# A change to a kernel

A Trainium2 kernel in raw Bass. Each change is traced through the code before it is run; then its result is given, and at the end why.

## The inputs

From the reference program:

~~~python
D_MODEL = 1024
BATCH = 1
SEQ = 256
DEPTH = 2
GRID_W = 64
CTX_LEN = 256
EPS = 1e-6
N_MOD = 6
MLA_HEADS = 4
Q_LORA = 256
KV_LORA = 128
QK_NOPE = 64
QK_ROPE = 32
V_HEAD = 64
MLA_WIDTH = MLA_HEADS * V_HEAD
MLA_SCALE = (QK_NOPE + QK_ROPE) ** -0.5
ROPE_THETA = 10000.0
Q_BLOCK = 128
SC_WIDTH = 256
SC_KERNEL = 3
SSD_HEADS = 8
SSD_HEAD_DIM = 64
SSD_WIDTH = SSD_HEADS * SSD_HEAD_DIM
SSD_GROUPS = 2
SSD_STATE = 64
SSD_CONV = 3
SSD_CHUNK = 128
SSD_GN = SSD_GROUPS * SSD_STATE
SSD_XBC = SSD_WIDTH + 2 * SSD_GN
D_MIX = MLA_WIDTH + SC_WIDTH + SSD_WIDTH
IN_MLA = Q_LORA + KV_LORA + QK_ROPE
IN_SC = 3 * SC_WIDTH
IN_SSD = SSD_WIDTH + SSD_XBC + 2 * SSD_HEADS
D_IN = IN_MLA + IN_SC + IN_SSD
D_FF = 4 * D_MODEL
HEAD_DIM = 64
PLE_DIM = 256
BLOCK = 128
N_MIXERS = 3
LN_EPS = 1e-5
DEEPNORM_ALPHA = (2 * DEPTH) ** 0.25
DEEPNORM_BETA = (8 * DEPTH) ** -0.25
A_GROUPS = ((128, 1), (512, 4), (2048, 16))
A_HEADS = D_MODEL // HEAD_DIM
A_WIDTH = A_HEADS * HEAD_DIM
def setup_inputs(seed=0):
    out = dict(first_inputs(seed))
    for name, value in second_inputs(seed + 1).items():
        if name != "x":
            out[name + "_2"] = value
    return out
def setup_inputs(seed=0):
    import zlib
    import numpy as np
    out = dict(_drawn_inputs(seed))
    spreads = {}
    factors = {'ctx': 4.209,
     'mla_q_norm': 8.0,
     'w_uq': 3.072,
     'mla_kv_norm': 8.0,
     'ssd_conv_b': 8.0,
     'ssd_d': 30.777,
     'b_sinks_2': 8.0,
     'ssd_a_log': 7.032,
     'ssd_dt_bias': 2.987,
     'ssd_norm': 3.229}
    for name, (base, spread) in spreads.items():
        noise = np.random.default_rng([zlib.crc32(name.encode()), seed]).standard_normal(out[name].shape)
        drawn = base * np.exp(spread * noise) if base else spread * noise
        out[name] = jnp.asarray(drawn.astype(out[name].dtype))
    for name, factor in factors.items():
        out[name] = (out[name] * factor).astype(out[name].dtype)
    return out
~~~

## The kernel

This version passes the check below. Parts that the changes do not touch are left out, as marked.

~~~python
import math
import numpy as np
import concourse.bass as bass
from concourse import mybir
F32 = mybir.dt.float32
F32R = mybir.dt.float32r
ALU = mybir.AluOpType
ACT = mybir.ActivationFunctionType
AX = mybir.AxisListType
P = 128
D = 1024
KC = D // P
SEQ = 256
# ... lines 14 to 26 left out
CHUNKS = T // P
# ... lines 28 to 31 left out
HEAD = 64
HEADS = 16
SCALE = HEAD ** -0.5
RAW_SLOTS, HALF_SLOTS = 3, 4
# ... lines 36 to 58 left out
    inv = np.float32(10000.0) ** (-np.arange(0, half, 2, dtype=np.float32) / np.float32(half))
# ... lines 60 to 98 left out
    newest = [None]
    def tick(self, *keys):
        self.n += 1
        Signal.newest[0] = self
        for k in keys:
            self.mine[k] = self.n
        return self.sem, 1
    def at(self, key):
        return self.counts[key] if self.counts is not None else 1
class Waits:
    def __init__(self, engine):
        self.engine, self.reached = engine, {}
    def wait_ge(self, signal, value):
        if value > self.reached.get(signal.name, 0):
            self.reached[signal.name] = value
            self.engine.wait_ge(signal.sem, value)
class Unit:
    def __init__(self, kind, loads, n, key, id, blocks, x, t=None):
        self.kind, self.loads, self.n, self.key, self.id = kind, loads, n, key, id
# ... lines 118 to 120 left out
def build(nc, A, out, counts):
# ... lines 122 to 152 left out
    s_e2 = signal("e2")
# ... lines 154 to 202 left out
    s_mx2 = signal("mx2")
    s_norm_sum = signal("norm_sum")
    s_o2 = signal("o2")
# ... lines 206 to 208 left out
    s_p2 = signal("p2")
# ... lines 210 to 218 left out
    s_parts_y2 = signal("parts_y2")
    s_pj = signal("pj")
    s_pt2 = signal("pt2")
# ... lines 222 to 224 left out
    s_rope2 = signal("rope2")
    s_rs = signal("rs")
    s_s2 = signal("s2")
# ... lines 228 to 244 left out
    s_t2 = signal("t2")
    s_u_out = signal("u_out")
    s_v2 = signal("v2")
# ... lines 248 to 263 left out
    s_y2_hi = signal("y2_hi")
    s_y_copy = signal("y_copy")
    s_ya = signal("ya")
    s_yh = signal("yh")
    s_z2 = signal("z2")
    base = (nc.sbuf_base + 63) // 64 * 64
    end = nc.sbuf_usable_end
    where = {"at": base}
    def at(name, shape, offset, dt=F32):
        return nc.alloc_sbuf_tensor_at(name, shape, dt, offset=offset).ap()
    def size(shape):
        return (int(np.prod(shape[1:])) * 4 + 31) // 32 * 32
    def place(name, shape, dt=F32):
# ... lines 277 to 280 left out
    def region(start, items):
        made = []
        for name, shape, *dt in items:
            made.append(at(name, shape, start, *dt))
            start += size(shape)
        assert start <= end, (items[-1][0], start, end)
        return made, start
    raw = [place(f"raw{i}", [P, 8 * UNIT_COLS]) for i in range(RAW_SLOTS)]
    weights_at = where["at"]
# ... lines 290 to 292 left out
    wlo = [place(f"wlo{i}", [P, HALF], F32R) for i in range(HALF_SLOTS)]
    XT = place("XT", [P, KC, T])
# ... lines 295 to 300 stand in the diff
    last = place("last_sb", [P, 2, P])
    sel_r = at("sel_r", [P, 16, P], where["at"], F32R)
# ... lines 303 to 316 left out
    sinks = place("sinks_sb", [P, HEADS])
    sinks8 = place("sinks8_sb", [P, HEADS])
    eps_c = place("eps_c", [P, 2])
    small = place("small", [P, 64])
# ... lines 321 to 344 left out
    (QC, CK, KR, GC, GB, CV0, CV1), o = region(U0, [("QC", [P, 2, T]), ("CK", [P, T]), ("KR", [P, T]), ("GC", [P, 2, T]), ("GB", [P, 2, T]), ("CV0", [P, T]), ("CV1", [P, T])])
    (XP0, XP1, TP), o = region(o, [("XP0", [P, 2, 258]), ("XP1", [P, 2, 258]), ("TP", [P, 2, 2, 258])])
    (Sin, ST, XTK), o = region(U0, [("Sin", [P, 4, 512]), ("ST", [P, 4, 512]), ("XTK", [P, 4, 640])])
    SQS, RSS = XC[:, 0:4, :], XC[:, 4:6, :]
    CST = at("CST", [P, T], R5 + 10 * size([P, T]), F32R)
    (FH, FL), _ = region(R5, [("FH", [P, KC, T], F32R), ("FL", [P, KC, T], F32R)])
    HX, HXL = (at(n, [P, KC, SEQ], phase(o, 192), F32R) for n, o in (("HX", R3), ("HXL", R3 + size([P, KC, T]))))
    FX, FXL = (at(n, [P, KC, SEQ], phase(o, 192), F32R) for n, o in (("FX", R5), ("FXL", R5 + size([P, KC, T]))))
    (R320, R321, FQ0, FQ1), _ = region(R5 + 2 * size([P, KC, T]), [(n, [P, T]) for n in ("R320", "R321", "FQ0", "FQ1")])
    XP, CV, PR, PT = [XP0, XP1], [CV0, CV1], [[PR0, PR1], [PR2, PR3]], [PT0, PT1]
    MM_, Ce, ec, Bd = [M0, M1], [Ce0, Ce1], [ec0, ec1], [[Bd0, Bd1], [E00, E01], [E10, E11], [M0, M1]]
# ... lines 356 to 363 stand in the diff
    S0 = o
    (AQ0, AQ1, AK0, AK1, AV0, AV1), o = region(o, [(n, [P, 3, 2, SEQ]) for n in ("AQ0", "AQ1", "AK0", "AK1", "AV0", "AV1")])
    (V32, PJ, SQ8, YO0, YO1), _ = region(S0, [("V32", [P, KC, SEQ]), ("PJ", [P, KC, SEQ]), ("SQ8", [P, KC, SEQ])] + [(f"YO{i}", [P, D]) for i in (0, 1)])
    YO = [YO0, YO1]
    SH, RR, YA, AP_, AZ, AQ, AK, AV = [SH0, SH1], [RR0, RR1], [YA0, YA1], [AP0, AP1], [AZ0, AZ1], [AQ0, AQ1], [AK0, AK1], [AV0, AV1]
# ... lines 369 to 375 stand in the diff
    rope_in = nc.alloc_semaphore("rope_in")
    x_in = nc.alloc_semaphore("x_in")
# ... lines 378 to 382 left out
    units, steps = [], []
    def fm(w, rows, col, n, blocks, kind, key, x, t, between=None):
        src = w[rows:rows + D, col:col + n].rearrange("(k p) n -> p k n", p=P)
# ... lines 386 to 394 left out
    def proj_unit(i, part, between=None):
# ... lines 396 to 482 left out
        steps.append(("mod_fuse", l, "g2"))
        steps.append(("post", l, "ffn"))
# ... lines 485 to 497 stand in the diff
            for hq in range(4):
# ... lines 499 to 523 stand in the diff
        proj_unit(i, 1)
        steps.append(("ln", i))
# ... lines 526 to 533 left out
    for n, u in enumerate(split_units):
# ... lines 535 to 539 left out
    mods = [u.key for u in units if u.kind == "mod"]
# ... lines 541 to 549 stand in the diff
    def segs(t):
        return [(s, slice(SEQ * s, SEQ * s + SEQ)) for s in (0, 1) if t[0] <= SEQ * s < t[1]]
# ... lines 552 to 561 left out
    def parts(kind, l, which=None):
# ... lines 563 to 565 left out
    def part(i, kind, l, which, k, t):
        pair, t0 = parts(kind, l, which)
        return pair[i][:, k, t.start - t0:t.stop - t0]
    def hi_part(*where_):
        return part(0, *where_)
    def lo_part(*where_):
        return part(1, *where_)
    def x_parts(u):
        kind = u.x[0]
        if kind in ("h", "y", "f"):
            return parts(kind, *(u.x[1:] if kind == "h" else u.x[1:2]))
# ... lines 577 to 582 stand in the diff
    ctx_block = block.__enter__()
    @ctx_block.sync
    def _(engine):
        sp = Waits(engine)
        def load(dst, src, s):
            nc.sync.dma_start(dst, src).then_inc(s, 16)
        load(ident, A["k_ident"], vec_in)
        for name, (r, m) in VEC2.items():
            src = {"c": A["c"][0], "c_ctx": A["c_ctx"]}.get(name)
            if src is None:
                src = A[name[:4] + "_2"][int(name[-1])]
# ... lines 594 to 600 left out
        def constant_tables():
# ... lines 602 to 611 left out
            nc.sync.dma_start(sinks, A["b_sinks_2"][0].partition_broadcast(P)).then_inc(consts_in, 16)
# ... lines 613 to 615 left out
        for u in units:
# ... lines 617 to 621 left out
            if u.id >= RAW_SLOTS:
                before = units[u.id - RAW_SLOTS]
# ... lines 624 to 627 left out
            for off, width, src in u.loads:
                dst = raw[u.id % RAW_SLOTS][:, off:off + width].rearrange("p (k n) -> p k n", n=u.n)
# ... lines 630 to 644 left out
    def _(engine):
        pe = Waits(engine)
        readers = [()] * 8
        def acquire(b, *read_by):
            for signal, key in readers[b]:
                pe.wait_ge(signal, signal.at(key))
            readers[b] = read_by
            return banks[b]
# ... lines 653 to 767 left out
        def total(summed, key, src, n, ready, ready_key, read_by):
# ... lines 769 to 879 left out
        def ssd_head(l, h):
            cc = range(CHUNKS) if l == 0 else range(2, 4)
# ... lines 882 to 911 left out
        def norm_sum(l, which):
            t = ALL if which == "mix" else t_of(l)
            b = acquire(7, (s_inv, ("n", l, which)))
            for k in range(KC):
                pe.wait_ge(s_sq, s_sq.at(("n", l, which, k)))
                nc.tensor.matmul(b[:, 0:t[1] - t[0]], ones, SQ[k % 2][:, t[0]:t[1]], start=k == 0, stop=k == KC - 1)\
                    .then_inc(*s_norm_sum.tick(("n", l, which, k), *([("n", l, which)] if k == KC - 1 else [])))
# ... lines 919 to 980 stand in the diff
            b = acquire(7, (s_inv, ("ln", i)))
# ... lines 982 to 985 left out
        def p_split(i):
            engine.wait_ge(masks_in, 64)
            b = acquire(6, (s_p_lo, i))
# ... lines 989 to 1001 left out
        for st in steps:
# ... lines 1003 to 1038 left out
                ssd_state(*args)
            elif kind == "ssd_head":
# ... lines 1041 to 1056 stand in the diff
                ln_sum(*args)
            elif kind == "ln":
# ... lines 1059 to 1062 left out
    def _(engine):
        act = Waits(engine)
        f = nc.scalar.activation
        Signal.newest[0] = None
# ... lines 1067 to 1079 left out
        late = []
        def run_late():
            while late:
                late.pop(0)()
                act.wait_ge(*so_far())
        def bank(u, bi):
            act.wait_ge(s_gemm, s_gemm.at(("blk", u.id, bi)))
            return banks[bank_of[(u.id, bi)]]
        def square_y(l, which, m):
# ... lines 1089 to 1095 left out
            f(SQ[m % 2][:, t[0]:t[1]], YM[:, m, t[0]:t[1]], ACT.Square, scale=2 * D ** -0.5).then_inc(*s_sq.tick(("p", l, which, m)))
        xp_turn = [0]
        sh_turn = [0]
        def unit(u):
# ... lines 1100 to 1114 left out
            elif kind == "win":
                l, part = u.key
                if part == "val":
                    return
                for bi, (c0, m) in enumerate(u.blocks):
                    b = bank(u, bi)
                    t = u.t[bi]
                    ps = b[0:m, 0:t[1] - t[0]]
# ... lines 1123 to 1127 left out
                    elif part in ("q", "gc", "gb"):
                        dst = {"q": QC, "gc": GC, "gb": GB}[part]
# ... lines 1130 to 1171 left out
            elif kind in ("aq", "ak") or kind == "bkv":
                for bi in ((0, 1) if kind != "bkv" else (0,)):
                    b = bank(u, bi)
                    key = u.key + ((kind, bi) if kind != "bkv" else ("kb", 0))
                    if sh_turn[0] >= 2:
                        act.wait_ge(s_rope2, s_rope2.at(("n", sh_turn[0] - 2)))
# ... lines 1178 to 1182 left out
                if kind == "bkv":
                    for tt in (0, 1):
                        b = bank(u, 1)
                        b = banks[bank_of[(u.id, 1 + tt)]]
                        src = b[:, 0:P].rearrange("p (h d) -> p h d", h=2)
                        for dup in (0, 1):
                            ins = f(AV[0][:, 0:2, tt, 64 * dup:64 * dup + 64], src, ACT.Copy)
                        ins.then_inc(*s_vb2.tick(tt))
# ... lines 1191 to 1203 stand in the diff
                i, part = u.key
                for n in range(4):
                    if n == 2:
                        splits(u.halves_next)
                    m = 4 * part + n
                    f(PJ[:, m, :], bank(u, n)[:, 0:SEQ], ACT.Copy).then_inc(*s_pj.tick((i, m)))
                splits(u.halves_ahead)
            elif kind == "gate":
                i, j = u.key
                for bi in (0, 1):
# ... lines 1214 to 1216 left out
                    f(SH[m % 2], bank(u, bi)[:, 0:SEQ], ACT.Sigmoid).then_inc(*s_sg.tick(u.key + (bi,)))
                    if i == 0:
                        def part(m=m):
                            act.wait_ge(s_x2_new, s_x2_new.at((0, m)))
                            f(parts2("x2", 1)[0][:, m, :], XT[:, m, SEQ:T], ACT.Copy).then_inc(*s_x2_hi.tick((1, m)))
# ... lines 1222 to 1224 left out
        def rows(i):
            n = VEC_ROWS if i < 2 else VEC2_ROWS
            act.wait_ge(s_init_t, s_init_t.at(("vec", i)))
            f(VT[i][:, 0:n], banks[bank_of[("vec", i)]][:, 0:n], ACT.Copy).then_inc(*s_vt.tick(i))
        def init_x():
            run_late()
            for k in range(KC):
                act.wait_ge(s_init_t, s_init_t.at(("x", k)))
                f(XT[:, k, :], banks[bank_of[("x", k)]], ACT.Copy).then_inc(*s_xt.tick(k))
        def silu_c():
# ... lines 1235 to 1238 left out
            f(cs[:, :, 0:2], cs32.rearrange("p c k -> p k c"), ACT.Copy).then_inc(*s_cs.tick(0))
        def half_root(summed, key, src, dst, eps):
            act.wait_ge(summed, summed.at(key))
            f(dst, src, ACT.Abs_reciprocal_sqrt, bias=eps_c[:, eps:eps + 1]).then_inc(*s_rs.tick(key))
# ... lines 1243 to 1301 left out
        def mla_att(att, i):
# ... lines 1303 to 1310 left out
            if i < len(att):
                nk = T if att[i][2] else SEQ
                for j in (0, 1):
                    act.wait_ge(s_mla_mx, s_mla_mx.at((att[i], j)))
                    c = 8 * (i % 2)
                    f(PR[i % 2][j][:, 0:nk], banks[3 + j][:, 0:nk], ACT.Exp, bias=small[:, c + 2 + j:c + 3 + j], scale=MLA_SCALE,
                      accum_out=small[:, c + 4 + j:c + 5 + j]).then_inc(*s_mla_e.tick((att[i], j)))
# ... lines 1318 to 1337 left out
        def ssd_g(l):
# ... lines 1339 to 1343 left out
            for g in (0, 1):
                act.wait_ge(s_ssd_gt, s_ssd_gt.at((l, g)))
                f(GT[:, g, :], banks[5 + 2 * g], ACT.Copy).then_inc(*s_gt.tick((l, g)))
        def ssd_state(l, c):
            act.wait_ge(s_ssd_st, s_ssd_st.at((l, c, 1)))
            f(ST[:, c, :], banks[3 + c % 2], ACT.Copy).then_inc(*s_st.tick((l, c)))
        def ssd_head(l, h):
            cc = range(CHUNKS) if l == 0 else range(2, 4)
            t0 = cc[0] * P
            if h < SSD_HEADS:
# ... lines 1354 to 1356 left out
                for d in (0, 1):
                    r = slice(64 * d, 64 * d + 64)
                    act.wait_ge(s_ssd_row, s_ssd_row.at((l, h, d)))
                    f(ec[h % 2][r, t0:T], banks[3 + d][r, 0:T - t0], ACT.Exp).then_inc(*s_ecs.tick((l, h, d)))
# ... lines 1361 to 1367 left out
        def ssd_out(l):
# ... lines 1369 to 1371 left out
            for k in range(4):
                f(hi_part("y", l, None, k, sl), YM[:, k, sl], ACT.Copy).then_inc(*s_yh.tick((l, k)))
            for j in range(4):
                act.wait_ge(s_gz, s_gz.at((l, j)))
                f(SQS[:, j, sl], YM[:, 4 + j, sl], ACT.Square, scale=2 * 256 ** -0.5).then_inc(*s_ssd_sq.tick((l, j)))
            for g in (0, 1):
                half_root(s_ssd_sum, ("ssd", l, g), banks[3 + g][:, 0:t[1] - t[0]], RSS[:, g, sl], 0)
        def y_split(l):
            t = t_of(l)
            sl = slice(t[0], t[1])
# ... lines 1382 to 1416 stand in the diff
            act.wait_ge(*so_far())
            if kind == "unit":
# ... lines 1419 to 1433 left out
            elif kind == "consts":
                engine.wait_ge(consts_in, 16 * CONSTS)
                f(sel_r[0:48], sel[0:48], ACT.Copy).then_inc(*s_sel.tick(0))
# ... lines 1437 to 1463 left out
                y_split(*args)
            elif kind == "split2":
# ... lines 1466 to 1479 stand in the diff
                f(PH, banks[6].rearrange("p (k t) -> p k t", k=2), ACT.Copy).then_inc(*s_p_hi.tick(i))
            elif kind == "ln_sum":
                i = args[0]
                act.wait_ge(s_ln_total, s_ln_total.at((i, "mean")))
                f(SH[0], banks[7][:, 0:SEQ], ACT.Copy, scale=1.0 / D).then_inc(*s_ln_stat.tick((i, "mean")))
                for k in range(KC):
                    act.wait_ge(s_ln_d, s_ln_d.at((i, k)))
                    f(SQ8[:, k, :], V32[:, k, :], ACT.Square, scale=2 * D ** -0.5).then_inc(*s_ln_sq.tick((i, k)))
            elif kind == "ln":
# ... lines 1489 to 1491 left out
                for k in range(KC):
                    act.wait_ge(s_ln_v, s_ln_v.at((i, k)))
                    f(parts2("g2", i)[0][:, k, :], V32[:, k, :], ACT.Identity, bias=vec2(f"ln_b{i}", k)).then_inc(*s_g2_hi.tick((i, k)))
                for k in range(KC):
                    f(XT[:, k, SEQ:T], V32[:, k, :], ACT.Identity, bias=vec2(f"ln_b{i}", k)).then_inc(*s_ln_x.tick((i, k)))
            elif kind == "out":
                run_late()
                for j in (0, 1):
                    for half in (0, 1):
                        act.wait_ge(s_out_t, s_out_t.at((j, half)))
                        f(YO[j][:, 512 * half:512 * half + 512], banks[3 + half], ACT.Copy).then_inc(*s_out_rows.tick((j, half)))
    @ctx_block.vector
    def _(engine):
        dve = Waits(engine)
        v = nc.vector
        Signal.newest[0] = None
# ... lines 1508 to 1517 left out
        late = []
        def run_late():
            while late:
                late.pop(0)()
                dve.wait_ge(*so_far())
        def chain(ins):
            ins.then_inc(*s_dve_chain.tick(s_dve_chain.n))
            dve.wait_ge(*so_far())
        def bank(u, bi):
            dve.wait_ge(s_gemm, s_gemm.at(("blk", u.id, bi)))
            return banks[bank_of[(u.id, bi)]]
        def rest(dst, src, hi, ready):
            v.tensor_tensor(dst, src, hi.bitcast(F32), ALU.subtract).then_inc(*ready)
# ... lines 1531 to 1540 left out
        def unit(u):
# ... lines 1542 to 1552 left out
            elif kind == "win":
                l, part = u.key
# ... lines 1555 to 1609 left out
            elif kind in ("aq", "ak", "bkv"):
                for bi in ((0, 1) if kind != "bkv" else (0,)):
                    n = sh_turn[0]
                    b = bank(u, bi)
                    key = u.key + ((kind, bi) if kind != "bkv" else ("kb", 0))
                    i, hq, g = (1, 0, 0) if kind == "bkv" else u.key
# ... lines 1616 to 1618 left out
                    dve.wait_ge(s_cos2, s_cos2.at(key))
# ... lines 1620 to 1626 stand in the diff
                    else:
                        for kv in (0, 1):
                            for dup in (0, 1):
                                r, o = slice(64 * kv, 64 * kv + 64), slice(64 * dup, 64 * dup + 64)
                                ins = v.tensor_tensor(AK[0][o, 0, kv, :], RR[n % 2][r], SH[n % 2][r], ALU.add)
                        ins.then_inc(*s_rope2.tick(key, ("n", n)))
                    sh_turn[0] += 1
            elif kind == "out2":
                i, j = u.key
                for bi in (0, 1):
                    m = 2 * j + bi
                    v.scalar_tensor_tensor(out=V32[:, m, :], in0=XT[:, m, SEQ:T], scalar=ALPHA, in1=bank(u, bi)[:, 0:SEQ],
                                           op0=ALU.mult, op1=ALU.add).then_inc(*s_v32.tick(u.key + (bi,)))
                    def add(i=i, m=m):
# ... lines 1641 to 1650 left out
            elif kind == "gate":
                i, j = u.key
                for bi in (0, 1):
# ... lines 1654 to 1659 left out
                    v.tensor_tensor(XT[:, m, SEQ:T], XT[:, m, SEQ:T], RR[m % 2], ALU.add).then_inc(*s_x2_new.tick((i, m)))
                    if i == 0:
                        def part(m=m):
                            dve.wait_ge(s_x2_hi, s_x2_hi.at((1, m)))
                            dve.wait_ge(s_x2_new, s_x2_new.at((0, m)))
                            hi, lo = parts2("x2", 1)
                            rest(lo[:, m, :], XT[:, m, SEQ:T], hi[:, m, :], s_parts2.tick((1, m)))
                        late.append(part)
        def conv(l, name, j, blocks, src, dst, signal, key, s0=0):
# ... lines 1669 to 1708 left out
        def norm(l, which):
# ... lines 1710 to 1714 left out
            def low(k):
                dve.wait_ge(s_hh, s_hh.at((l, which, k)))
                dve.wait_ge(s_h32, s_h32.at((l, which, k)))
                rest(lo_part("h", l, which, k, sl), H32[k % 2][:, sl], hi_part("h", l, which, k, sl), s_parts.tick((l, which, k)))
# ... lines 1719 to 1818 left out
        def ssd_dt(l):
            dve.wait_ge(s_ssd_a, s_ssd_a.at((l, "dt")))
            ps = banks[5][:, 0:64].rearrange("p (c h) -> p c h", c=4)
# ... lines 1822 to 1886 left out
        def ssd_head(l, h):
            cc = range(CHUNKS) if l == 0 else range(2, 4)
# ... lines 1889 to 1934 left out
        def y_split(l):
            t = t_of(l)
            sl = slice(t[0], t[1])
            dve.wait_ge(s_ssd_yn, s_ssd_yn.at((l, 3)))
# ... lines 1939 to 1992 stand in the diff
            dve.wait_ge(*so_far())
            if kind == "unit":
                unit(args[0])
            elif kind == "silu_c":
                v.memset(cs, 0.0).then_inc(*s_cs_zero.tick(0))
                engine.wait_ge(vec_in, 16 * (1 + len(VEC2)))
                v.tensor_reduce(pick, ident.rearrange("p (q j) -> p j q", q=4)[:, 0:2, :], AX.X, ALU.add).then_inc(*s_pick.tick(0))
# ... lines 2000 to 2007 left out
            elif kind == "consts":
                engine.wait_ge(consts_in, 16 * CONSTS)
                v.tensor_scalar(sinks8, sinks, 1.0 / SCALE, None, ALU.mult).then_inc(*s_sinks8.tick(0))
# ... lines 2011 to 2037 left out
                y_split(*args)
# ... lines 2039 to 2052 stand in the diff
                v.tensor_tensor(PL_, banks[6].rearrange("p (k t) -> p k t", k=2), PH.bitcast(F32), ALU.subtract)\
                    .then_inc(*s_p_lo.tick(i))
            elif kind == "ln_sum":
                i = args[0]
                run_late()
# ... lines 2058 to 2060 left out
            elif kind == "ln":
# ... lines 2062 to 2064 left out
                hi, lo = parts2("g2", i)
# ... lines 2066 to 2076 left out
    def _(engine):
        pool = Waits(engine)
        Signal.newest[0] = None
# ... lines 2080 to 2082 left out
        nc.gpsimd.memset(small, 0.0).then_inc(*s_ones.tick(1))
        for l in range(LAYERS):
            for name, (r, m) in VEC.items():
                src = A[name][l]
                if name in ("sc_conv_w", "ssd_conv_w"):
                    src = src.rearrange("a (b p) -> (a b) p", p=P)
                else:
                    src = src.rearrange("(a p) -> a p", p=P)
                nc.gpsimd.dma_start(vrow[r:r + m, l, :], src).then_inc(rows_in, 16)
        for st in steps:
# ... lines 2093 to 2166 left out
def kernel(**inputs):
# ... lines 2168 to 2172 left out
    def program(counts):
        nc = _bacc.Bacc("TRN2", target_bir_lowering=False, num_devices=1)
        arrays, A = {}, {}
        for name in _INS:
            a = _np.ascontiguousarray(inputs[name])
            arrays[f"in_{name}_dram"] = a
            A[name] = nc.dram_tensor(f"in_{name}_dram", a.shape, _mybir.dt.from_np(a.dtype), kind="ExternalInput").ap()
        for name, a in tables.items():
            arrays[f"k_{name}_dram"] = a
            A["k_" + name] = nc.dram_tensor(f"k_{name}_dram", a.shape, _mybir.dt.from_np(a.dtype), kind="ExternalInput").ap()
# ... lines 2183 to 2188 left out
~~~

## The check

Each version is built for the chip and then run in the instruction-level simulator with its race detector on. The run must end, and the outputs must be finite and agree with the reference within bounds. A version can fail by a data race, a semaphore race, a deadlock, NaN or inf, wrong values, a read of memory that it has not written, or a refusal by the build. The simulator fills memory that was never written with NaN and refuses most reads of bytes that still belong to an earlier tile.

## Change 1, to the kernel above

~~~diff
--- before.py
+++ after.py
@@ -295,6 +295,7 @@
     ident = place("ident_sb", [P, P])
     ones = place("ones_sb", [P, P])
     rope = place("rope_sb", [P, 2, SEQ])
+    APT = at("APT", [P, 2, 1152], where["at"])
     axial = place("axial_sb", [P, 2, SEQ])
     tri = place("tri_sb", [P, 2, P])
     tri_neg = place("tri_neg_sb", [P, 2, P])
@@ -356,8 +357,7 @@
     XN, H32, SQ, R32, FQ = [XN0, XN1, XN2, XN3], [H320, H321], [SQ0, SQ1], [R320, R321], [FQ0, FQ1]
     (HA, LA_, YH, YL), o = region(phase(R3, 192), [("HA", [P, KC, SEQ], F32R), ("LA2", [P, KC, SEQ], F32R), ("YH", [P, KC, SEQ], F32R), ("YL", [P, KC, SEQ], F32R)])
     (mask_a, mask_b, ptok), o = region(o, [("mask_a_sb", [P, 1152]), ("mask_b_sb", [P, 384]), ("ptok", [P, 2, LAYERS, 256])])
-    (SH0, SH1, RR0, RR1, YA0, YA1, A0), o = region(o, [(n, [P, SEQ]) for n in ("SH0", "SH1", "RR0", "RR1")] + [("YA0", [P, 2, SEQ]), ("YA1", [P, 2, SEQ]), ("APT", [P, 1152])])
-    APT = A0
+    (SH0, SH1, RR0, RR1, YA0, YA1, A0), o = region(o, [(n, [P, SEQ]) for n in ("SH0", "SH1", "RR0", "RR1")] + [("YA0", [P, 2, SEQ]), ("YA1", [P, 2, SEQ]), ("spare", [P, 1152])])
     (PH, PL_), _ = region(o, [("PH", [P, 2, SEQ], F32R), ("PLo", [P, 2, SEQ], F32R)])
     (AP0, AP1), o = region(o, [("AP0", [P, 1152]), ("AP1", [P, 1152])])
     (AZ0, AZ1), o = region(o, [("AZ0", [P, 2, SEQ]), ("AZ1", [P, 2, SEQ])])
@@ -369,7 +369,8 @@
     banks = [nc.alloc_psum_tensor(f"bank{i}", [P, 512], F32).ap() for i in range(4)]
     wide = nc.alloc_psum_tensor("bank45", [P, 1024], F32).ap()
     banks += [wide[:, 0:512], wide[:, 512:1024]]
-    banks += [nc.alloc_psum_tensor(f"bank{i}", [P, 512], F32).ap() for i in (6, 7)]
+    wide_odd = nc.alloc_psum_tensor("bank67", [P, 1024], F32).ap()
+    banks += [wide_odd[:, 0:512], wide_odd[:, 512:1024]]
     bank_of = {}
     raw_in = [nc.alloc_semaphore(f"raw_in{i}") for i in range(RAW_SLOTS)]
     consts_in = nc.alloc_semaphore("consts_in")
@@ -485,13 +486,31 @@
     seq2 = [(0, SEQ)] * 2
     steps.append(("split2", 0))
     aw = A["a_w_in_2"][0]
-    heads = []
-    def att2_step():
-        n = len(heads)
-        i = n // (HEADS + 2)
-        h = n % (HEADS + 2)
-        heads.append(n)
-        steps.append(("att2", *((i, h - lag) if 0 <= h - lag < HEADS else None for lag in range(3))))
+    PAIRS = HEADS // 2
+    a_slots = {}
+    for p, at_units in enumerate(((10, 11, 13, 14), (14, 15, 17, 18), (20, 21, 23, 24), (24, 25, 27, 28),
+                                  (30, 31, 32, 33), (33, 34, 35, 36), (36, 37, 38, 40), (39, 40, 41, 42))):
+        for kind, n in zip(("att2_first", "att2_second", "att2_turn", "att2_pv"), at_units):
+            a_slots.setdefault(n, []).append((kind, (0, p)))
+    def a_step(n):
+        for kind in ("att2_pv", "att2_turn", "att2_first", "att2_second"):
+            for st in a_slots.get(n, []):
+                if st[0] == kind:
+                    steps.append(st)
+    def a_tail():
+        a_step(41)
+        a_step(42)
+    b_turn = [0]
+    def b_step():
+        p = b_turn[0]
+        b_turn[0] += 1
+        if p >= 2:
+            steps.append(("att2_pv", (1, p - 2)))
+        if 1 <= p <= PAIRS:
+            steps.append(("att2_turn", (1, p - 1)))
+        if p < PAIRS:
+            steps.append(("att2_first", (1, p)))
+            steps.append(("att2_second", (1, p)))
     for i in range(LAYERS):
         x = ("x2", i)
         if i == 0:
@@ -499,25 +518,19 @@
                 us = [(3 * g * D + off + 256 * hq, "a" + what, g) for g in range(3) for what, off in (("q", 0), ("k", D))]
                 us += [(9 * D + 256 * hq, "az", 0)] + [(3 * g * D + 2 * D + 256 * hq, "av", g) for g in range(3)]
                 for n, (col, kind, g) in enumerate(us):
+                    a_step(10 * hq + n)
                     fm(aw, 0, col, 256, two, kind, (i, hq, g), x, seq2)
-                    if hq > 0 and n < 4 or hq == 3 and n >= 7:
-                        att2_step()
-            att2_step()
-            att2_step()
+            a_step(40)
         else:
             src = A["b_w_in_2"][0]
             fm(src, 0, D, 256, [(0, P), (P, P)], "bkv", (i, 0), x, seq2)
             for n, (kind, hq) in enumerate((("aq", 0), ("az", 0), ("aq", 1), ("az", 1), ("aq", 2), ("az", 2), ("aq", 3), ("az", 3))):
                 fm(src, 0, 256 * hq + (D + 256 if kind == "az" else 0), 256, two, kind, (i, hq, 0), x, seq2,
-                   att2_step if n >= 1 else None)
-                if n >= 1:
-                    att2_step()
-            att2_step()
-            att2_step()
-            att2_step()
+                   b_step if n == 7 else None)
+                b_step()
         for j in range(4):
             fm(A["a_w_out_2" if i == 0 else "b_w_out_2"][0], 0, 256 * j, 256, two, "out2", (i, j), ("y2", i), seq2,
-               att2_step if j == 0 else None)
+               (a_tail if i == 0 else b_step) if j == 0 else None)
         steps.append(("p_split", i))
         steps.append(("ln_sum", i))
         proj_unit(i, 0)
@@ -541,9 +554,6 @@
     mod_no = {key: n for n, key in enumerate(mods)}
     last_win = {u.key[0]: u.id for u in units if u.kind == "win"}
     mla_last = {l: (l, MLA_HEADS - 1, 1) for l in range(LAYERS)}
-    all_heads = [st[1] for st in steps if st[0] == "att2" and st[1]]
-    before_head = dict(zip(all_heads, [None] + all_heads[:-1]))
-    before_head[None] = None
     mod_step = {st[1].key: n for n, st in enumerate(steps) if st[0] == "unit" and st[1].kind == "mod"}
     def half_size(u):
         return 2 * u.n if u.kind == "proj" else 4 * u.n
@@ -577,6 +587,14 @@
         if kind == "p2":
             return (PH, PL_), 0
         return parts2(kind, u.x[1]), 0
+    def att_p(ip, e):
+        i, p = ip
+        return AP_[e] if i == 0 else AP_[e][:, 384 * (p % 2):384 * (p % 2) + 384]
+    def att_pt(ip, e):
+        i, p = ip
+        return APT[:, e, :] if i == 0 else APT[:, e, 384 * (p % 2):384 * (p % 2) + 384]
+    def att_col(ip, what, e=0, part=0):
+        return 16 + 20 * (ip[1] % 2) + 4 * what + 2 * e + part
     def parts2(kind, i):
         return (HA, LA_) if (kind == "y2") == (i == 1) else (YH, YL)
     block = nc.Block()
@@ -919,62 +937,79 @@
         def post(l, which):
             t = t_of(l)
             total(s_norm_sum, ("p", l, which), ACC[:, t[0]:t[1]], t[1] - t[0], s_acc, ("p", l, which, KC - 1), (s_inv, ("p", l, which)))
-        def att2(ih):
-            i, h = ih
+        def att2_scores(ip, part):
+            i, p = ip
             G = 3 if i == 0 else 1
-            buf, hl = (h // 4) % 2, h % 4
-            blk, r = hl // 2, slice(64 * (hl % 2), 64 * (hl % 2) + 64)
+            buf, blk = (p // 2) % 2, p % 2
             q = AQ[buf]
-            b0 = acquire(3, (s_mx2, (ih, 0)))
-            acquire(4, (s_mx2, (ih, 1)))
-            acquire(5, (s_mx2, (ih, 1)))
+            if i == 0 and part == 0:
+                dst = [acquire(3 + 3 * e, (s_mx2, (ip, part, e))) for e in (0, 1)]
+            elif i == 0:
+                for b in range(4, 8):
+                    acquire(b, (s_mx2, (ip, part, b // 6)))
+                dst = [wide, wide_odd]
+            elif part == 0:
+                dst = [acquire(3 + 3 * e, (s_mx2, (ip, 1, e))) for e in (0, 1)]
+            else:
+                dst = [banks[3][:, P:], banks[6][:, P:]]
+            n = P if part == 0 else SEQ
             for g in range(G):
-                pe.wait_ge(s_rope2, s_rope2.at((i, h // 4, g, "aq", blk)))
-                if i == 0:
-                    pe.wait_ge(s_rope2, s_rope2.at((i, h // 4, g, "ak", blk)))
-                    k_ = AK[buf][r, g, blk, :]
-                else:
-                    pe.wait_ge(s_rope2, s_rope2.at((1, 0, "kb", 0)))
-                    k_ = AK[0][r, 0, h // 8, :]
-                nc.tensor.matmul(b0[:, g * P:(g + 1) * P], q[r, g, blk, 0:P], k_[:, 0:P], start=True, stop=True)
-                ins = nc.tensor.matmul(wide[:, g * SEQ:(g + 1) * SEQ], q[r, g, blk, P:SEQ], k_, start=True, stop=True)
-            ins.then_inc(*s_s2.tick(ih))
-        def att2_turn(ih, batches):
-            i, h = ih
+                pe.wait_ge(s_rope2, s_rope2.at((i, p // 2, g, "aq", blk)))
+                pe.wait_ge(s_rope2, s_rope2.at((i, p // 2, g, "ak", blk) if i == 0 else (1, 0, "kb", 0)))
+                for e in (0, 1):
+                    r = slice(64 * e, 64 * e + 64)
+                    k_ = AK[buf][r, g, blk, :] if i == 0 else AK[0][r, 0, p // 4, :]
+                    ins = nc.tensor.matmul(dst[e][:, g * n:(g + 1) * n], q[r, g, blk, part * P:part * P + P], k_[:, 0:n],
+                                           start=True, stop=True)
+            ins.then_inc(*s_s2.tick((ip, part)))
+        def att2_turn(ip):
+            i, p = ip
             G = 3 if i == 0 else 1
-            p_ = AP_[h % 2]
-            pe.wait_ge(s_p2, s_p2.at((ih, 1)))
+            pe.wait_ge(s_p2, s_p2.at(ip))
             dst = []
             for g in range(G):
                 dst += [(g * SEQ, g * P), (g * SEQ + P, G * P + g * SEQ)]
             for g in range(G):
                 dst += [(G * SEQ + g * P, G * P + g * SEQ + P)]
-            for n in batches:
-                b = acquire(6 if n % 2 == 0 else 7, (s_pt2, (ih, n)))
-                for o, src in dst:
-                    if o // 512 == n:
-                        ins = nc.tensor.transpose(b[:, o % 512:o % 512 + P], p_[:, src:src + P], ident)
-                ins.then_inc(*s_t2.tick((ih, n)))
-        def att2_pv(ih):
-            i, h = ih
+            for n in range(3 if i == 0 else 1):
+                for e in (0, 1):
+                    if i == 1:
+                        b = acquire(4 + 3 * e, (s_pt2, (ip, 0, e)))
+                    elif n < 2:
+                        b = acquire(3 + 3 * e + n, (s_pt2, (ip, n, e)))
+                    elif e == 0:
+                        b = acquire(5, (s_pt2, (ip, 2, 0)))
+                    for o, src in dst:
+                        if o // 512 == n:
+                            to = o % 512 + (P * e if n == 2 else 0)
+                            ins = nc.tensor.transpose(b[:, to:to + P], att_p(ip, e)[:, src:src + P], ident)
+                    if n < 2:
+                        ins.then_inc(*s_t2.tick((ip, n, e)))
+            if i == 0:
+                ins.then_inc(*s_t2.tick((ip, 2, 0)))
+        def att2_pv(ip):
+            i, p = ip
             G = 3 if i == 0 else 1
-            buf, hl = (h // 4) % 2, h % 4
-            blk = hl // 2
-            pe.wait_ge(s_pt2, s_pt2.at((ih, (G * 384 - 1) // 512)))
-            b = acquire(7, (s_ya, ih))
+            buf, blk = (p // 2) % 2, p % 2
+            b = acquire(5, (s_ya, ip))
+            for e in (0, 1):
+                pe.wait_ge(s_pt2, s_pt2.at((ip, 2, 0) if i == 0 else (ip, 0, e)))
             if i == 0:
                 for g in range(G):
-                    pe.wait_ge(s_v2, s_v2.at((i, h // 4, g, 0)))
-                    pe.wait_ge(s_v2, s_v2.at((i, h // 4, g, 1)))
+                    pe.wait_ge(s_v2, s_v2.at((i, p // 2, g, 0)))
+                    pe.wait_ge(s_v2, s_v2.at((i, p // 2, g, 1)))
             else:
                 pe.wait_ge(s_vb2, s_vb2.at(1))
-            def v(g, kt):
-                return AV[buf][:, g, kt, blk * P:blk * P + P] if i == 0 else AV[0][:, h // 8, kt, 0:P]
+            def v(g, kt, e):
+                return AV[buf][:, g, kt, blk * P + 64 * e:blk * P + 64 * e + 64] if i == 0 else AV[0][:, p // 4, kt, 64 * e:64 * e + 64]
             for g in range(G):
-                nc.tensor.matmul(b[:, 0:SEQ], v(g, 0), APT[:, g * SEQ:(g + 1) * SEQ], start=g == 0, stop=False)
+                for e in (0, 1):
+                    nc.tensor.matmul(b[64 * e:64 * e + 64, 0:SEQ], v(g, 0, e), att_pt(ip, e)[:, g * SEQ:(g + 1) * SEQ], start=g == 0, stop=False)
             for g in range(G):
-                ins = nc.tensor.matmul(b[:, P:SEQ], v(g, 1), APT[:, G * SEQ + g * P:G * SEQ + (g + 1) * P], start=False, stop=g == G - 1)
-            ins.then_inc(*s_o2.tick(ih))
+                for e in (0, 1):
+                    ins = nc.tensor.matmul(b[64 * e:64 * e + 64, P:SEQ], v(g, 1, e), att_pt(ip, e)[:, G * SEQ + g * P:G * SEQ + (g + 1) * P],
+                                           start=False, stop=g == G - 1)
+            ins.then_inc(*s_o2.tick(ip))
         def ln_sum(i):
             total(s_ln_total, (i, "mean"), RR[0], SEQ, s_ln_acc, (i, "mean"), (s_ln_stat, (i, "mean")))
         def ln(i):
@@ -1041,16 +1076,14 @@
                 ssd_head(*args)
             elif kind == "ssd_out":
                 ssd_out(*args)
-            elif kind == "att2":
-                newest, next_, oldest = args
-                if oldest:
-                    att2_pv(oldest)
-                if next_:
-                    att2_turn(next_, (0,))
-                if newest:
-                    att2(newest)
-                if next_ and next_[0] == 0:
-                    att2_turn(next_, (1, 2))
+            elif kind == "att2_first":
+                att2_scores(*args, 0)
+            elif kind == "att2_second":
+                att2_scores(*args, 1)
+            elif kind == "att2_turn":
+                att2_turn(*args)
+            elif kind == "att2_pv":
+                att2_pv(*args)
             elif kind == "p_split":
                 p_split(*args)
             elif kind == "ln_sum":
@@ -1191,13 +1224,13 @@
             elif kind == "av":
                 i, hq, g = u.key
                 if hq >= 2:
-                    act.wait_ge(s_o2, s_o2.at((i, 4 * (hq - 2) + 3)))
+                    act.wait_ge(s_o2, s_o2.at((i, 2 * (hq - 2) + 1)))
                 for bi in (0, 1):
                     f(AV[hq % 2][:, g, bi, :], bank(u, bi)[:, 0:256], ACT.Copy).then_inc(*s_v2.tick(u.key + (bi,)))
             elif kind == "az":
                 i, hq, g = u.key
                 if hq >= 2:
-                    act.wait_ge(s_ya, s_ya.at((i, 4 * (hq - 2) + 3)))
+                    act.wait_ge(s_ya, s_ya.at((i, 2 * (hq - 2) + 1)))
                 for bi in (0, 1):
                     f(AZ[hq % 2][:, bi, :], bank(u, bi)[:, 0:SEQ], ACT.Silu).then_inc(*s_z2.tick(u.key + (bi,)))
             elif kind == "proj":
@@ -1382,35 +1415,41 @@
             for k in range(4, KC):
                 act.wait_ge(s_ssd_yn, s_ssd_yn.at((l, k - 4)))
                 f(hi_part("y", l, None, k, sl), YM[:, k, sl], ACT.Copy).then_inc(*s_yh.tick((l, k)))
-        def att2(ih):
-            i, h = ih
+        def att2_exp(ip, part):
+            i, p = ip
             G = 3 if i == 0 else 1
-            c = 16 + 16 * (h % 2)
-            p_ = AP_[h % 2]
-            for j, (a, n) in enumerate(((0, G * P), (G * P, G * SEQ))):
-                act.wait_ge(s_mx2, s_mx2.at((ih, 2 + j)))
-                f(p_[:, a:a + n], p_[:, a:a + n], ACT.Exp, bias=small[:, c + 2 + j:c + 3 + j], scale=SCALE,
-                  accum_out=small[:, c + 4 + j:c + 5 + j]).then_inc(*s_e2.tick((ih, j)))
+            a, n = (0, G * P) if part == 0 else (G * P, G * SEQ)
+            act.wait_ge(s_mx2, s_mx2.at((ip, "neg", part)))
+            for e in (0, 1):
+                neg, total = att_col(ip, 1, e, part), att_col(ip, 2, e, part)
+                p_ = att_p(ip, e)
+                f(p_[:, a:a + n], p_[:, a:a + n], ACT.Exp, bias=small[:, neg:neg + 1], scale=SCALE,
+                  accum_out=small[:, total:total + 1]).then_inc(*s_e2.tick((ip, part, e)))
                 if i == 1:
-                    f(small[:, c + 8 + j:c + 9 + j], sinks[:, h:h + 1], ACT.Exp, bias=small[:, c + 2 + j:c + 3 + j])\
-                        .then_inc(*s_e2.tick((ih, j), (ih, "sink", j)))
-        def att2_turn(ih):
-            i, h = ih
-            G = 3 if i == 0 else 1
-            prev = before_head[ih]
-            if prev:
-                act.wait_ge(s_o2, s_o2.at(prev))
-            for n in range((G * 384 + 511) // 512):
-                w = min(512, G * 384 - 512 * n)
-                act.wait_ge(s_t2, s_t2.at((ih, n)))
-                f(APT[:, 512 * n:512 * n + w], banks[6 if n % 2 == 0 else 7][:, 0:w], ACT.Copy).then_inc(*s_pt2.tick((ih, n)))
-        def att2_y(ih):
-            i, h = ih
-            if h % 4 == 3:
-                act.wait_ge(s_ya, s_ya.at(ih))
-                for b in (0, 1):
-                    k = 2 * (h // 4) + b
-                    f(parts2("y2", i)[0][:, k, :], YA[(h // 4) % 2][:, b, :], ACT.Copy).then_inc(*s_y2_hi.tick((i, k)))
+                    sink = att_col(ip, 4, e, part)
+                    f(small[:, sink:sink + 1], sinks[:, 2 * p + e:2 * p + e + 1], ACT.Exp, bias=small[:, neg:neg + 1])\
+                        .then_inc(*s_e2.tick((ip, part, e)))
+        def att2_turn(ip):
+            i, p = ip
+            if p >= (1 if i == 0 else 2):
+                act.wait_ge(s_o2, s_o2.at((i, p - 1 if i == 0 else p - 2)))
+            elif i == 1:
+                act.wait_ge(s_o2, s_o2.at((0, PAIRS - 1)))
+            if i == 0:
+                for n in (0, 1):
+                    for e in (0, 1):
+                        act.wait_ge(s_t2, s_t2.at((ip, n, e)))
+                        f(APT[:, e, 512 * n:512 * n + 512], banks[3 + 3 * e + n], ACT.Copy).then_inc(*s_pt2.tick((ip, n, e)))
+                act.wait_ge(s_t2, s_t2.at((ip, 2, 0)))
+                f(APT[:, :, 1024:1152], banks[5][:, 0:SEQ].rearrange("p (e q) -> p e q", e=2), ACT.Copy).then_inc(*s_pt2.tick((ip, 2, 0)))
+            else:
+                for e in (0, 1):
+                    act.wait_ge(s_t2, s_t2.at((ip, 0, e)))
+                    f(att_pt(ip, e), banks[4 + 3 * e][:, 0:384], ACT.Copy).then_inc(*s_pt2.tick((ip, 0, e)))
+        def att2_y(ip):
+            i, p = ip
+            act.wait_ge(s_ya, s_ya.at(ip))
+            f(parts2("y2", i)[0][:, p, :], YA[(p // 2) % 2][:, p % 2, :], ACT.Copy).then_inc(*s_y2_hi.tick(ip))
         act.wait_ge(s_ones, s_ones.at(1))
         for st in steps:
             kind, args = st[0], st[1:]
@@ -1466,14 +1505,14 @@
                 for k in range(KC):
                     act.wait_ge(s_x_new, s_x_new.at((1, "ffn", k)))
                     f(HA[:, k, :], XT[:, k, SEQ:T], ACT.Copy).then_inc(*s_x2_hi.tick((0, k)))
-            elif kind == "att2":
-                newest, next_, oldest = args
-                if next_:
-                    att2_turn(next_)
-                if newest:
-                    att2(newest)
-                if oldest:
-                    att2_y(oldest)
+            elif kind == "att2_first":
+                att2_exp(*args, 0)
+            elif kind == "att2_second":
+                att2_exp(*args, 1)
+            elif kind == "att2_turn":
+                att2_turn(*args)
+            elif kind == "att2_pv":
+                att2_y(*args)
             elif kind == "p_split":
                 i = args[0]
                 act.wait_ge(s_p_t, s_p_t.at(i))
@@ -1620,7 +1659,7 @@
                     dve.wait_ge(s_sin2, s_sin2.at(n))
                     if kind != "bkv":
                         if hq >= 2:
-                            dve.wait_ge(s_s2, s_s2.at((i, 4 * (hq - 2) + 3)))
+                            dve.wait_ge(s_s2, s_s2.at(((i, 2 * (hq - 2) + 1), 1)))
                         dst = (AQ if kind == "aq" else AK)[hq % 2]
                         v.tensor_tensor(dst[:, g, bi, :], RR[n % 2], SH[n % 2], ALU.add)\
                             .then_inc(*s_rope2.tick(key, ("n", n)))
@@ -1939,54 +1978,68 @@
             for k in range(4, KC):
                 dve.wait_ge(s_yh, s_yh.at((l, k)))
                 rest(lo_part("y", l, None, k, sl), YM[:, k, sl], hi_part("y", l, None, k, sl), s_parts_y.tick((l, k)))
-        def att2(ih):
-            i, h = ih
+        def att2_max(ip, part):
+            i, p = ip
             G = 3 if i == 0 else 1
-            c = 16 + 16 * (h % 2)
-            p_ = AP_[h % 2]
+            a, n = (0, G * P) if part == 0 else (G * P, G * SEQ)
             mask = mask_a if i == 0 else mask_b
-            if ih == (0, 0):
+            if ip == (0, 0):
                 engine.wait_ge(masks_in, 64)
-            dve.wait_ge(s_s2, s_s2.at(ih))
-            if before_head[before_head[ih]]:
-                before = before_head[before_head[ih]]
-                dve.wait_ge(s_t2, s_t2.at((before, 2 if before[0] == 0 else 0)))
-            parts = ((0, G * P, banks[3]), (G * P, G * SEQ, wide))
-            for j, (a, n, ps) in enumerate(parts):
-                v.tensor_tensor_reduce(out=p_[:, a:a + n], in0=ps[:, 0:n], in1=mask[:, a:a + n], scale=1.0, scalar=-3e38,
-                                       op0=ALU.add, op1=ALU.max, accum_out=small[:, c + j:c + j + 1])\
-                    .then_inc(*s_mx2.tick((ih, j)))
-            dve.wait_ge(s_mx2, s_mx2.at((ih, 1)))
+            dve.wait_ge(s_s2, s_s2.at((ip, part if i == 0 else 1)))
+            if part == 0 and p >= (1 if i == 0 else 2):
+                dve.wait_ge(s_t2, s_t2.at(((i, p - 1), 2, 0) if i == 0 else ((i, p - 2), 0, 1)))
+            for e in (0, 1):
+                if i == 0:
+                    src = banks[3 + 3 * e] if part == 0 else (wide, wide_odd)[e]
+                else:
+                    src = banks[3 + 3 * e][:, part * P:]
+                c = att_col(ip, 0, e, part)
+                v.tensor_tensor_reduce(out=att_p(ip, e)[:, a:a + n], in0=src[:, 0:n], in1=mask[:, a:a + n], scale=1.0, scalar=-3e38,
+                                       op0=ALU.add, op1=ALU.max, accum_out=small[:, c:c + 1]).then_inc(*s_mx2.tick((ip, part, e)))
+            dve.wait_ge(s_mx2, s_mx2.at((ip, part, 1)))
+            c, neg = att_col(ip, 0), att_col(ip, 1)
+            if i == 0:
+                v.tensor_scalar(small[:, neg:neg + 4].rearrange("p (e t) -> p t e", t=2)[:, part, :],
+                                small[:, c:c + 4].rearrange("p (e t) -> p t e", t=2)[:, part, :], -SCALE, None, ALU.mult)\
+                    .then_inc(*s_mx2.tick((ip, "neg", part)))
+            elif part == 1:
+                for e in (0, 1):
+                    cc = slice(c + 2 * e, c + 2 * e + 2)
+                    ins = v.tensor_scalar(small[:, cc], small[:, cc], sinks8[:, 2 * p + e:2 * p + e + 1], None, ALU.max)
+                chain(ins)
+                v.tensor_scalar(small[:, neg:neg + 4], small[:, c:c + 4], -SCALE, None, ALU.mult)\
+                    .then_inc(*s_mx2.tick((ip, "neg", 0), (ip, "neg", 1)))
+            if part == 1:
+                late.append(lambda: att2_scale(ip))
+        def att2_scale(ip):
+            i, p = ip
+            G = 3 if i == 0 else 1
+            dve.wait_ge(s_e2, s_e2.at((ip, 1, 1)))
+            total, inv, sink = (att_col(ip, w) for w in (2, 3, 4))
             if i == 1:
-                chain(v.tensor_scalar(small[:, c:c + 2], small[:, c:c + 2], sinks8[:, h:h + 1], None, ALU.max))
-            v.tensor_scalar(small[:, c + 2:c + 4], small[:, c:c + 2], -SCALE, None, ALU.mult)\
-                .then_inc(*s_mx2.tick((ih, 2), (ih, 3)))
-            dve.wait_ge(s_e2, s_e2.at((ih, 1)))
-            if i == 1:
-                chain(v.tensor_tensor(small[:, c + 4:c + 6], small[:, c + 4:c + 6], small[:, c + 8:c + 10], ALU.add))
-            chain(v.reciprocal(small[:, c + 6:c + 8], small[:, c + 4:c + 6]))
-            for j, (a, n, ps) in enumerate(parts):
-                v.tensor_scalar(p_[:, a:a + n], p_[:, a:a + n], small[:, c + 6 + j:c + 7 + j], None, ALU.mult)\
-                    .then_inc(*s_p2.tick((ih, j)))
-        def att2_y(ih):
-            i, h = ih
-            blk = (h % 4) // 2
-            r = slice(64 * (h % 2), 64 * (h % 2) + 64)
-            buf = (h // 4) % 2
-            dve.wait_ge(s_o2, s_o2.at(ih))
-            dve.wait_ge(s_z2, s_z2.at((i, h // 4, 0, blk)))
-            if h % 4 == 0 and h >= 8:
-                dve.wait_ge(s_y2_hi, s_y2_hi.at((i, 2 * (h // 4 - 2) + 1)))
-            v.tensor_tensor(YA[buf][r, blk, :], banks[7][r, 0:SEQ], AZ[buf][r, blk, :], ALU.mult).then_inc(*s_ya.tick(ih))
-        def att2_y_low(ih):
-            i, h = ih
-            if h % 4 == 3:
-                buf = (h // 4) % 2
+                chain(v.tensor_tensor(small[:, total:total + 4], small[:, total:total + 4], small[:, sink:sink + 4], ALU.add))
+            chain(v.reciprocal(small[:, inv:inv + 4], small[:, total:total + 4]))
+            for e in (0, 1):
+                p_ = att_p(ip, e)
+                for part, (a, n) in enumerate(((0, G * P), (G * P, G * SEQ))):
+                    c = att_col(ip, 3, e, part)
+                    ins = v.tensor_scalar(p_[:, a:a + n], p_[:, a:a + n], small[:, c:c + 1], None, ALU.mult)
+            ins.then_inc(*s_p2.tick(ip))
+        def att2_y(ip):
+            i, p = ip
+            buf, blk = (p // 2) % 2, p % 2
+            dve.wait_ge(s_o2, s_o2.at(ip))
+            dve.wait_ge(s_z2, s_z2.at((i, p // 2, 0, blk)))
+            if p >= 4:
+                dve.wait_ge(s_y2_hi, s_y2_hi.at((i, p - 4)))
+            elif i == 1:
+                dve.wait_ge(s_y2_hi, s_y2_hi.at((0, p + 4)))
+            v.tensor_tensor(YA[buf][:, blk, :], banks[5][:, 0:SEQ], AZ[buf][:, blk, :], ALU.mult).then_inc(*s_ya.tick(ip))
+            def low():
                 hi, lo = parts2("y2", i)
-                for b in (0, 1):
-                    k = 2 * (h // 4) + b
-                    dve.wait_ge(s_y2_hi, s_y2_hi.at((i, k)))
-                    rest(lo[:, k, :], YA[buf][:, b, :], hi[:, k, :], s_parts_y2.tick((i, k)))
+                dve.wait_ge(s_y2_hi, s_y2_hi.at(ip))
+                rest(lo[:, p, :], YA[buf][:, blk, :], hi[:, p, :], s_parts_y2.tick(ip))
+            late.append(low)
         dve.wait_ge(s_ones, s_ones.at(1))
         for at_step, st in enumerate(steps):
             kind, args = st[0], st[1:]
@@ -2039,14 +2092,14 @@
             elif kind == "split2":
                 for k in (KC - 2, KC - 1):
                     split2(k)
-            elif kind == "att2":
-                newest, next_, oldest = args
-                if oldest:
-                    att2_y(oldest)
-                if newest:
-                    att2(newest)
-                if oldest:
-                    att2_y_low(oldest)
+            elif kind == "att2_first":
+                att2_max(*args, 0)
+            elif kind == "att2_second":
+                att2_max(*args, 1)
+            elif kind == "att2_turn":
+                run_late()
+            elif kind == "att2_pv":
+                att2_y(*args)
             elif kind == "p_split":
                 i = args[0]
                 dve.wait_ge(s_p_hi, s_p_hi.at(i))
~~~

### Trace

1. The diff, hunk by hunk.
- `APT` becomes `[P, 2, 1152]` at `where["at"]` after `rope`, without advancing. The old place becomes `spare`.
- Banks 6 and 7 become `wide_odd`.
- The steps become `att2_first`, `att2_second`, `att2_turn` and `att2_pv` per head pair, from `a_slots` and `b_step`.
- `before_head` goes. `att_p`, `att_pt` and `att_col` arrive.
- PE: scores, transposes and PV per pair, on banks 3 to 7.
- ACT: exp, APT copies and y high part; the `av` and `az` waits take pair keys.
- DVE: max, deferred scale, y and deferred low part; the rope wait takes a pair key.
- All three dispatchers change.

2. Does `APT` land on live bytes? It takes 2*1152*4 = 9216 bytes. `axial` is 2048, and `tri`, `tri_neg` and `last` are 1024 each, so 5120 together. The remaining 4096 bytes fall in the 8192 bytes at `sel_r`. `tri`, `last` and `sel` match constants of the first network, whose last use precedes the first `att2_turn`. Whether `axial` is read by the second network's rope steps stands in lines left out, as do the placements after `sel_r`. `rope` is left clear. The printed lines show no later reader of the covered bytes.

3. PSUM. Four single banks, `bank45` and `bank67` make eight. In layer 0, part 0 uses banks 3 and 6 (384 columns). Part 1 uses `wide` and `wide_odd` at columns 0, 256 and 512, each 256 wide, so no matmul crosses a bank. The reader key `b // 6` is 0 for banks 4 and 5, and 1 for 6 and 7, which matches the DVE's e. Rows 0-63 and 64-127 are different row tiles. The Trainium skill's PSUM page says that row tiles must not share a bank at once; here e=0 and e=1 always go to different banks. Layer 1 keeps bank 3 for e=0 and bank 6 for e=1, 128+256 = 384 columns, with DVE waiting for `(ip, 1)` before reading either part.

4. Transposes. With G=3 the offsets are 0,128,256,384 (n=0), 512,640,768,896 (n=1) and 1024 (n=2). Banks are 3+3e, 4+3e, and bank 5 at `P*e`. ACT copies bank 5 columns 0:256 as (e q) into `APT[:, :, 1024:1152]`, which matches. With G=1 the offsets 0,128,256 go to banks 4 and 7, and 384 columns are copied. Every use passes through `acquire`, except the second e in bank 5, where both halves are read only after the single tick.

5. PV in one bank with two starts: does the second clear the first? e=0 writes partitions 0-63 and e=1 writes 64-127. The PSUM page limits the zero region to the written quadrants, so they are separate. The 0:SEQ matmul with `start=g == 0` sets the bits of both column halves, and the P:SEQ ones accumulate. `v` takes 64 columns at `blk*P + 64*e`, the right head.

6. Layer 0 schedule. Each hq has ten units. Pair 0: 10, 11, 13, 14, after hq 0 is complete. Pair 4: 30, 31, 32, 33, after hq 2. Pair 6 starts at 36: units 30-35 are its q and k, already issued. Its PV at 40 follows `az` at 36 and `av` at 37-39. Pair 7: 39, 40, then 41 and 42 in `a_tail`. At 40 the order is PV of 6 and then second of 7; bank 5 is freed by `s_ya` of pair 6, which DVE issues in its PV step first. No cycle.

7. APT reuse. ACT waits `s_o2((0, p-1))` before the copy. PV precedes the next turn everywhere: 14<17, 18<23, 24<27, 28<32, 33<35, 36<38, 40<41. AP reuse: first of pair 7 at 39 waits for `s_t2((0,6),2,0)`, issued at 38. These close.

8. Layer 1 schedule. `b_step` runs p=0..6 after n=0..6, p=7 as `between` of n=7, p=8 after it, p=9 in out2. Pair 0 needs `aq` 0 (n=0); pair 2 comes after n=2; pair 6 after n=6. PV 4 at p=6 follows `az` 2 at n=5; PV 6 at p=8 follows `az` 3; PV 7 is at p=9. Unit `az` 3 waits `s_ya((1,3))`, issued at p=5. Unit `aq` 3 waits `s_s2((1,3),1)`, issued at p=3. ACT's part 0 exp waits for `"neg", 0`, ticked in DVE's second step, which needs only PE's second; that acquires nothing from ACT, so no deadlock.

9. Layer 1 buffers. AP and APT alternate at 384*(p%2). Max of p waits for the transposes of p-2, and the copy waits for PV of p-2. Pairs 0 and 1 wait for `s_o2((0,7))` at APT; for AP, DVE already waited for that same PV in `att2_y`. PV in turn came after ACT's copies of those transposes.

10. Statistics. `att_col` reaches 16+20+16+3 = 55, within 64 and zeroed by the memset. The old maximum was 41; any users of 42 to 55 elsewhere would be in lines left out. The stride-2 write for part 1 touches neg columns 1 and 3, while ACT may read 0 and 2: interleaved, disjoint bytes. Columns are reused two pairs on, after `att2_scale` waited for `s_e2(ip,1,1)`. In scale, the add and reciprocal go through `chain`. The two sink `tensor_scalar` ops carry one semaphore, on the later one; the PSUM page calls the VectorE queue strict FIFO, and the `AK` rope writes already signal only the last op of a loop.

11. Deferred work. Scale of p enters `late` at second, and `run_late` at turn runs it at the latest; PE's turn waits for `s_p2(ip)`, so this order suffices. The low part of PV 7 is appended in out2's `between`, and the gemm needs it. Who flushes it? Nothing printed does so before `ln_sum`. However, gate (0,3) appends its `part` at the end of its branch, and the next step is `bkv`, whose gemm needs that part. So a flush must stand in DVE's `unit` start (left out) for the earlier code to end. That probably covers out2 as well.

12. YA and y2. `att2_y` waits `s_y2_hi((i,p-4))`, or `(0,p+4)` in layer 1: the same buf and blk. DVE's own low read was flushed by an earlier turn at the latest. Tick keys (i,k) with k=p match the consumers' k. Bank 5 is read on full partitions with AZ in SBUF, which is one PSUM input and legal.

13. Weighing. The bank, slot and key traces all close. The riskiest new access is ACT's write of `APT` over `axial` and the tables behind it; its placement just past `rope` and the first network's completed use close it as far as printed. The flush of the last low part rests on step 11's inference. No certain fault was met, so the forecast is a pass.

Verdict before the run: it passes the check (chance of passing: 77 in 100).

### Result

The version passed the check. It also gave the right result on a Trainium2 chip.

## Why change 1 passed

A near version failed with a data race:

~~~text
PsumBankConflict: PSUM bank conflict (core 0): DVE READ(bank3) and the earlier PE WRITE(bank3) both use PSUM bank 3, partitions 0-31, and nothing orders them: the earlier instruction is PE instruction #8301 and engine DVE is only synchronized with PE instructions through #8300.
Prior Instruction I-10251 :  PE Matmult out=[dt.float32@bank3_set+128:[[512, 128], [1, 256]]] in=[dt.float32@AK0_201_set:[[1536, 64], [1, 256]], dt.float32@AQ0_199_set+128:[[1536, 64], [1, 128]]] start_tensor_calc=True stop_tensor_calc=True tile_size=(64, 128) tile_position=(0, 0) 
[cut]
~~~

From that version to this one:

~~~diff
--- before.py
+++ after.py
@@ -1986,5 +1986,5 @@
             if ip == (0, 0):
                 engine.wait_ge(masks_in, 64)
-            dve.wait_ge(s_s2, s_s2.at((ip, part)))
+            dve.wait_ge(s_s2, s_s2.at((ip, part if i == 0 else 1)))
             if part == 0 and p >= (1 if i == 0 else 2):
                 dve.wait_ge(s_t2, s_t2.at(((i, p - 1), 2, 0) if i == 0 else ((i, p - 2), 0, 1)))
~~~

The place most easily broken is layer 1, where both score parts of a head share a bank: part 0 in columns 0 to 127, part 1 in `banks[3][:, P:]` or `banks[6][:, P:]`. PE issues part 1 with no wait on DVE's read of part 0. In layer 0 part 1 goes to `wide` and `wide_odd`, behind `acquire`.

What keeps it right is `dve.wait_ge(s_s2, s_s2.at((ip, part if i == 0 else 1)))`: in layer 1, DVE reads neither part until part 1's last matmul has ticked.

The near version waited for `(ip, part)`. Its message names PE #8301, writing `bank3_set+128` with 256 columns from `AQ0` at +128 and `AK0`, while DVE was synchronized only through #8300. That is the first matmul of part 1, e=0; the +128 and the unshifted `AK0` fit pair (1, 0). The DVE reader is likely `att2_max` part 0, since its instruction is cut.

The deciding rule is in the message and in the Trainium skill's PSUM page: accesses by two engines are kept apart by bank and quadrant, so disjoint columns do not help. The near version was not run on a chip; the page says such a collision raises an error, and a colliding reader mostly gets wrong data.

The trace in hindsight. The forecast was right. Step 3 decided it: "with DVE waiting for `(ip, 1)` before reading either part" is the line the near version lacked, though the step did not say that the shared bank makes it necessary. The recounts hold: 5120 + 4096 = 9216 bytes, column 55, and every PV before the next turn. Step 13 ranked the `APT` overlay first, while the near fault lay in step 3's wait. Steps 2, 10 and 11 rested on left-out lines (later readers of `axial` and `sel_r`, users of `small` 42 to 55, the flush at the start of DVE's `unit`). The passing run settles these for the simulator, and the chip run gave the right result.

To carry over. When a change puts two separately signalled matmul groups in one PSUM bank and quadrant, with no wait of PE on the first group's reader between them, check that the first reader waits for the last matmul into that bank, not only for the group whose columns it reads.
